# A change to a kernel

A Trainium2 kernel in Tile for eight cores. Each change is traced through the code before it is run; then its result is given, and at the end why.

## The inputs

From the reference program:

~~~python
D_MODEL = 1024
BATCH = 1
SEQ = 2048
DEPTH = 2
CTX_LEN = 256
GRID_W = 64
Q_BLOCK = 128
ROPE_THETA = 10000.0
EPS = 1e-6
A_HEAD_DIM = 128
A_HEADS = D_MODEL // (2 * A_HEAD_DIM)
A_KV_HEADS = A_HEADS // 2
A_WIDTH = A_HEADS * A_HEAD_DIM
A_KV_WIDTH = A_KV_HEADS * A_HEAD_DIM
B_HEAD_DIM = 64
B_HEADS = D_MODEL // (4 * B_HEAD_DIM)
B_QK_WIDTH = B_HEADS * 2 * B_HEAD_DIM
B_WIDTH = B_HEADS * 2 * B_HEAD_DIM
ATTN_WIDTH = A_WIDTH + B_WIDTH
KV_COLS = 2 * A_KV_WIDTH + B_QK_WIDTH + B_WIDTH
ATTN_IN_COLS = KV_COLS + A_WIDTH + B_QK_WIDTH + ATTN_WIDTH
F_GROUPS = 4
F_WIDTH = D_MODEL
F_GROUP_DIM = F_WIDTH // F_GROUPS
N_ATTN_LAYERS = (DEPTH + 1) // 2
N_FOURIER_LAYERS = DEPTH // 2
kernel_name = "hybrid_gqa_diffattn_fourier_dit"
_drawn_inputs = setup_float32
def setup_float32(seed: int = 0) -> dict:
    key = jax.random.key(0)
    ks = jax.random.split(key, 24)
    nrm = lambda k, shape: jax.random.normal(k, shape, dtype=jnp.float32)
    D = D_MODEL
    return {
        "x": nrm(ks[0], (BATCH, SEQ, D)),
        "c": nrm(ks[1], (BATCH, D)),
        "ctx": nrm(ks[2], (BATCH, CTX_LEN, D)),
        "c_ctx": nrm(ks[3], (D,)),
        "ada_w": nrm(ks[4], (DEPTH, D, 3 * D)) * (0.5 * D ** -0.5),
        "ada_b": nrm(ks[5], (DEPTH, 3 * D)) * 0.01,
        "norm_g": 1.0 + 0.02 * nrm(ks[6], (DEPTH, D)),
        "attn_in_w": nrm(ks[7], (N_ATTN_LAYERS, D, ATTN_IN_COLS)) * D ** -0.5,
        "attn_qn_g": 1.0 + 0.02 * nrm(ks[8], (N_ATTN_LAYERS, A_HEAD_DIM)),
        "attn_kn_g": 1.0 + 0.02 * nrm(ks[9], (N_ATTN_LAYERS, A_HEAD_DIM)),
        "lam_q1": 0.1 * nrm(ks[10], (N_ATTN_LAYERS, B_HEAD_DIM)),
        "lam_k1": 0.1 * nrm(ks[11], (N_ATTN_LAYERS, B_HEAD_DIM)),
        "lam_q2": 0.1 * nrm(ks[12], (N_ATTN_LAYERS, B_HEAD_DIM)),
        "lam_k2": 0.1 * nrm(ks[13], (N_ATTN_LAYERS, B_HEAD_DIM)),
        "attn_subln_g": 1.0 + 0.02 * nrm(ks[14], (N_ATTN_LAYERS, 2 * B_HEAD_DIM)),
        "attn_out_w": nrm(ks[15], (N_ATTN_LAYERS, ATTN_WIDTH, D)) * ATTN_WIDTH ** -0.5,
        "fourier_in_w": nrm(ks[16], (N_FOURIER_LAYERS, D, 2 * F_WIDTH)) * D ** -0.5,
        "fourier_out_w": nrm(ks[17], (N_FOURIER_LAYERS, F_WIDTH, D)) * F_WIDTH ** -0.5,
        "final_g": 1.0 + 0.02 * nrm(ks[18], (D,)),
    }
def setup_float32(seed=0):
    import zlib
    import numpy as np
    out = dict(_drawn_inputs(seed))
    spreads = {}
    factors = {'ctx': 4.33,
     'c_ctx': 2.81,
     'ada_b': 6.892,
     'norm_g': 8.0,
     'attn_qn_g': 8.0,
     'attn_kn_g': 8.0,
     'lam_q1': 64.0,
     'lam_k1': 4.906,
     'lam_q2': 64.0,
     'lam_k2': 43.656,
     'attn_subln_g': 31.72,
     'final_g': 8.408}
    for name, (base, spread) in spreads.items():
        noise = np.random.default_rng([zlib.crc32(name.encode()), seed]).standard_normal(out[name].shape)
        drawn = base * np.exp(spread * noise) if base else spread * noise
        out[name] = __import__('jax').numpy.asarray(drawn.astype(out[name].dtype))
    for name, factor in factors.items():
        out[name] = (out[name] * factor).astype(out[name].dtype)
    return out
def setup_inputs():
    return {k: jnp.asarray(v).astype(jnp.bfloat16) for k, v in setup_float32(0).items()}
~~~

## The kernel

This version passes the check below. Parts that the changes do not touch are left out, as marked.

~~~python
import ml_dtypes
import numpy as np
import concourse.bass as bass
import concourse.tile as tile
from concourse import mybir
from concourse.libnrt import get_dma_mask_from_physical, logical_to_physical_core_id
F32 = mybir.dt.float32
BF = mybir.dt.bfloat16
F16 = mybir.dt.float16
AF = mybir.ActivationFunctionType
OP = mybir.AluOpType
AX = mybir.AxisListType
ET = mybir.EngineType
N_CORES = 8
GROUPS = [list(range(8))]
D = 1024
SEQ = 2048
TOK = 256
EPS = 1e-6
ALL = ("core_a", "core_b", "hbm")
def input_shard_spec():
    return {
        "x": (None, ALL, None),
        "ctx": (None, ALL, None),
        "ada_w": (None, None, ALL),
        "ada_b": (None, ALL),
    }
def _rope_tables(dim):
    rows = np.repeat(np.arange(SEQ // 64, dtype=np.float32), 64)
    cols = np.tile(np.arange(64, dtype=np.float32), SEQ // 64)
    quarter = dim // 4
    inv = (10000.0 ** (-np.arange(quarter, dtype=np.float32) / quarter)).astype(np.float32)
    ang = np.stack([rows[:, None] * inv, cols[:, None] * inv], axis=1)
    c, s = np.cos(ang), np.sin(ang)
    C = np.stack([c, c], axis=2).reshape(SEQ, dim)
    S = np.stack([-s, s], axis=2).reshape(SEQ, dim)
    return C.astype(np.float32), S.astype(np.float32)
def _phys(logical):
    return int(logical_to_physical_core_id(logical, node_id_4=0, trn_type="TRN2"))
def _bf(a):
    return np.ascontiguousarray(a).astype(ml_dtypes.bfloat16)
def kernel(tc, ins, outs):
# ... lines 43 to 65 left out
    with contextlib.ExitStack() as es:
        pers = es.enter_context(tc.sbuf_pool(name="pers", bufs=1))
        work = es.enter_context(tc.sbuf_pool(name="work", bufs=2))
        dram = es.enter_context(tc.tile_pool(name="dramp", bufs=1, space=bass.MemoryType.DRAM))
        def T(shape, dt, name, pool=pers):
            return pool.tile(shape, dt, name=name)
# ... lines 72 to 79 left out
        ctx_sb = work.tile([32, D], BF, name="ctx_sb", bufs=1)
        nc.sync.dma_start(out=cvec[:, :, 0], in_=ins["c"][0, :].rearrange("(k p) -> p k", p=128))
        nc.scalar.dma_start(out=cvec[:, :, 1], in_=ins["c_ctx"][:].rearrange("(k p) -> p k", p=128))
        wpool_cm = tc.sbuf_pool(name="wproj", bufs=1)
        wpool = wpool_cm.__enter__()
        ada_w = [None, None]
        def load_ada(l):
            ada_w[l] = wpool.tile([128, 8, 384], BF, name="ada_w", tag="ada_w")
            nc.sync.dma_start(out=ada_w[l][:], in_=ins["ada_w"][l].rearrange("(k p) c -> p k c", p=128))
# ... lines 89 to 106 left out
        def wblock(parts):
            w = wpool.tile([128, 8, 512], BF, name="wblk", tag="wblk", bufs=5)
            o = 0
            for c0, n in parts:
                nc.sync.dma_start(
                    out=w[:, :, o : o + n], in_=w_in[0, :, c0 : c0 + n].rearrange("(k p) c -> p k c", p=128))
                o += n
            return w
        kvpool_cm = tc.sbuf_pool(name="kv", bufs=1, side="right")
        kvpool = kvpool_cm.__enter__()
        kT_all = kvpool.tile([128, 8, 6, 288], F16, name="kT_all")
        v_all = kvpool.tile([128, 8, 2, 6, 130], BF, name="v_all")
        vc_all = kvpool.tile([128, 2, 6, 130], BF, name="vc_all")
        kT_mine = wpool.tile([128, 6, 288], F16, name="kT_mine")
        v_mine = wpool.tile([128, 2, 6, 130], BF, name="v_mine")
        kcT = kvpool.tile([128, 6, 256], F16, name="kcT")
        vc_mine = wpool.tile([32, 6, 130], BF, name="vc_mine")
        vcD = dram.tile([256, 780], BF, name="vcD")
        qT = kvpool.tile([128, 8, 256], F16, name="qT")
# ... lines 126 to 130 left out
        def allgather(dst, src, pattern, stream):
            with tc.collective(replica_groups=GROUPS, shared_outs=[dst], sems=1, stream=stream) as cc:
                (s,) = cc.sems
                inc = cc.remote_dma_broadcast_einops(dst, src, remote_sem=s, repeat=pattern)
                cc.wait_inc(s, inc, acquire=[dst])
            return cc.last_trigger.ins
        def after_send(trigger):
            with tc.issue_after(trigger):
                return nc.gpsimd.memset(mark[:], 0.0).ins
        @contextlib.contextmanager
        def after(ins):
            traced = nc.cur_bb.bb.instructions
            n = len(traced)
            yield
            for i in traced[n:]:
                if "DMA" in type(i).__name__ and not "Remote" in type(i).__name__:
                    tc.add_manual_dep(
                        i, ins.name,
                        mybir.DependencyInfo(mybir.DependencyClass.Sync, mybir.DependencyReason.DATA))
        def alltoall(dst, src, stream):
            with tc.collective(replica_groups=GROUPS, shared_outs=[dst], sems=1, stream=stream) as cc:
                (s,) = cc.sems
                inc = cc.remote_dma_broadcast_einops(dst, src, remote_sem=s, rearrange="R p S f -> S p R f")
                cc.wait_inc(s, inc, acquire=[dst])
        def rstd_of(dst, ssq, p, n, scale):
            nc.gpsimd.tensor_scalar(dst, ssq, scale, EPS, op0=OP.mult, op1=OP.add)
            nc.gpsimd.tensor_tensor(dst, dst, mhalf[:p, :n], op=OP.pow)
        psS_cm = tc.psum_pool(name="psS", bufs=2)
        psS = psS_cm.__enter__()
        psA_cm = tc.psum_pool(name="psA", bufs=2)
        psA = psA_cm.__enter__()
        def big():
            return psA.tile([128, 512], F32, name="big", tag="big", bufs=4)
        def tp(dt=F16):
            return psA.tile([128, 8, 128], dt, name="tp", tag="tp", bufs=2)
# ... lines 166 to 170 left out
        modsD = [dram.tile([2, 3072], F32, name=f"modsD{l}") for l in range(2)]
        mods_mine = [T([2, 384], F32, f"mods_mine{l}") for l in range(2)]
        def ada(l):
            ps = big()
            for k in range(8):
                nc.tensor.matmul(ps[0:2, 0:384], silc[:, k, :], ada_w[l][:, k, :], start=k == 0, stop=k == 7)
            nc.vector.tensor_tensor(mods_mine[l][:], ps[0:2, 0:384], ada_b[:, l], op=OP.add)
            return allgather(modsD[l][:], mods_mine[l][:], "R p f -> S p (R f)", f"ada{l}")
        w_kB = wblock([(512, 512)])
        ada(0)
        hT = wpool.tile([128, 8, 288], F16, name="hT")
        ssx = T([128, 3], F32, "ssx")
        rsx = T([128, 3], F32, "rsx")
        xn = wpool.tile([128, 3, D], F16, name="xn", tag="xn")
        for t in range(3):
            src, p = (x_sb[:, t], 128) if t < 2 else (ctx_sb[:], 32)
            junk = work.tile([128, D], BF, name="junkb", bufs=1)
            nc.scalar.activation(junk[:p], src, AF.Square, accum_out=ssx[:p, t : t + 1])
            rstd_of(rsx[:p, t : t + 1], ssx[:p, t : t + 1], p, 1, 1.0 / D)
            nc.vector.tensor_scalar(xn[:p, t], src, rsx[:p, t : t + 1], None, op0=OP.mult)
        warm = psS.tile([128, 512], F32, name="warm", tag="S")
# ... lines 192 to 199 left out
        cT = psS.tile([128, 8, 32], F16, name="cT", tag="S")
# ... lines 201 to 205 left out
        for tab, gi, sc in ((tabq, 0, 128.0 ** -0.5), (tabk, 1, 1.0)):
# ... lines 207 to 222 left out
        def mod_cols(l, ncol):
            mr = T([32, 128], F32, f"mrows{l}")
            for q in range(2):
                last = nc.sync.dma_start(
                    out=mr[16 * q : 16 * q + 16, :], in_=modsD[l][q, 0:2048].rearrange("(a c) -> a c", c=128))
            ps = psS.tile([128, 512], F32, name="tpm", tag="S")
            nc.tensor.transpose(ps[:, 0:32], mr[:], ident32[0:32, 0:32])
            cols = T([128, 2, 8, 2], F32, f"cols{l}")
            v = ps[:, 0:32].rearrange("p (s a k) -> p a k s", s=2, a=2)
            nc.vector.tensor_copy(cols[:, 0], v[:, 0])
            for q in range(ncol):
                nc.vector.scalar_tensor_tensor(
                    cols[:, 1, :, q], v[:, 1, :, q], 1.0, ngc[:, l, :], op0=OP.add, op1=OP.mult
                )
            return cols, last.ins
# ... lines 238 to 252 left out
        for k in (0, 4, 1, 5, 2, 6, 3, 7):
            src = xT[k // 4].rearrange("p a b -> p (a b)")[:, (k % 4) * 256 : (k % 4 + 1) * 256]
            a, b = cols0[:, 1, k, 0:1], cols0[:, 0, k, 0:1]
            if k < 4:
                nc.vector.tensor_scalar(hT[:, k, 0:256], src, a, b, op0=OP.mult, op1=OP.add)
            else:
                nc.scalar.activation(hT[:, k, 0:256], src, AF.Identity, bias=b, scale=a)
        def proj(w, c0, n, t):
            p = 128 if t < 2 else 32
            ps = big()
            for k in range(8):
                nc.tensor.matmul(
                    ps[:p, 0:n], hT[:, k, t * 128 : t * 128 + p], w[:, k, c0 : c0 + n], start=k == 0, stop=k == 7)
            return ps
        NB = 4
        scr = wpool.tile([128, 3, 4, 128], F32, name="scr", tag="xn")
        def new_r16():
            return wpool.tile([128, 8, 128], F16, name="r16", tag="r16", bufs=5)
        def heads(ps, p, n):
            return ps[:p, 0 : n * 128].rearrange("p (h d) -> p h d", d=128)
        def part_B(r16, ps, p, t, tabB):
            pv = heads(ps, p, NB)
            if tabB is None:
                nc.vector.tensor_copy(r16[:p, :NB], pv)
                return
            t1 = scr[:, 0]
            t2 = scr[:, 1]
            nc.vector.tensor_tensor(
                t1.rearrange("p h (s d) -> p (h s) d", d=64),
                pv.rearrange("p h (s d) -> p (h s) d", d=64),
                tabB[:, t, 0].unsqueeze(1).to_broadcast([128, 2 * NB, 64]),
                op=OP.mult,
            )
            kb = pv.rearrange("p h (s a f q) -> p (h s) a f q", s=2, f=2, q=16)
            ob = t2.rearrange("p h (s a f q) -> p (h s) a f q", s=2, f=2, q=16)
            sb5 = tabB[:, t, 1].rearrange("p (a f q) -> p a f q", f=2, q=16)
            for f in range(2):
                nc.vector.tensor_tensor(
                    ob[:, :, :, f], kb[:, :, :, 1 - f],
                    sb5[:, :, f].unsqueeze(1).to_broadcast([128, 2 * NB, 2, 16]), op=OP.mult)
            nc.vector.tensor_tensor(r16[:, :NB], t1, t2, op=OP.add)
        def part_A(r16, ps, p, nA, t, tabA):
            pv = heads(ps, p, nA)
            kn = wpool.tile([128, 4, 128], F32, name="kn", tag="kn", bufs=2)
            ss = work.tile([128, 4], F32, name="ss")
            rs = work.tile([128, 4], F32, name="rs")
            junk = work.tile([128, 128], F32, name="junk2")
            for h in range(nA):
                nc.scalar.activation(junk[:p], pv[:, h], AF.Square, accum_out=ss[:p, h : h + 1])
            rstd_of(rs[:p, :nA], ss[:p, :nA], p, nA, 1.0 / 128)
            return lambda: part_A2(r16, pv, kn, rs, p, nA, t, tabA)
        def part_A2(r16, pv, kn, rs, p, nA, t, tabA):
            n = NB + nA
            if tabA is None:
                for h in range(nA):
                    nc.vector.scalar_tensor_tensor(
                        r16[:p, NB + h], pv[:, h], rs[:p, h : h + 1], gqk[:p, 1], op0=OP.mult, op1=OP.mult)
                return
            for h in range(nA):
                nc.scalar.activation(kn[:, h], pv[:, h], AF.Copy, scale=rs[:, h : h + 1])
            t1 = scr[:, 2]
            t2 = wpool.tile([128, 4, 128], F32, name="t2a", tag="t2a")
            nc.gpsimd.tensor_tensor(
                t1[:, :nA], kn[:, :nA], tabA[:, t, 0].unsqueeze(1).to_broadcast([128, nA, 128]), op=OP.mult
            )
            k5 = kn[:, :nA].rearrange("p h (a f q) -> p h a f q", f=2, q=32)
            o5 = t2[:, :nA].rearrange("p h (a f q) -> p h a f q", f=2, q=32)
            s5 = tabA[:, t, 1].rearrange("p (a f q) -> p a f q", f=2, q=32)
            for f in range(2):
                nc.gpsimd.tensor_tensor(
                    o5[:, :, :, f], k5[:, :, :, 1 - f],
                    s5[:, :, f].unsqueeze(1).to_broadcast([128, nA, 2, 32]), op=OP.mult)
            nc.gpsimd.tensor_tensor(r16[:, NB:n], t1[:, :nA], t2[:, :nA], op=OP.add)
        def transpose_heads(r16, p, h0, h1, dst):
            ps = tp(F16)
            for h in range(h0, h1):
                nc.tensor.transpose(ps[:, h, :p], r16[:p, h], ident16[:p, :p])
            nc.scalar.copy(dst[:, h0:h1], ps[:, h0:h1, :p])
        with tc.manual_schedule(engines={ET.PE, ET.Activation, ET.DVE}):
            kr = [new_r16() for t in range(3)]
            P3 = (128, 128, 32)
            def k_mm(t):
                part_B(kr[t], proj(w_kB, 0, 512, t), P3[t], t, tabkb if t < 2 else None)
                return part_A(kr[t], proj(w_A, 256, 256, t), P3[t], 2, t, tabk if t < 2 else None)
            def k_T(t, h0, h1):
                transpose_heads(kr[t], P3[t], h0, h1, kT_mine[:, :, t * 128 : t * 128 + P3[t]])
            def v_mm(t):
                dst = v_mine[:, t] if t < 2 else vc_mine[:]
                ps = proj(w_vB, 0, 512, t)
                nc.scalar.copy(dst[:, 0:4, 0:128], heads(ps, P3[t], 4))
                ps = proj(w_A, 0, 256, t)
                nc.vector.tensor_copy(dst[:, 4:6, 0:128], heads(ps, P3[t], 2))
            def mod_ctx():
                for k in range(8):
                    a, b = cols0[:, 1, k, 1:2], cols0[:, 0, k, 1:2]
                    nc.vector.tensor_scalar(hT[:, k, 256:288], cT[:, k], a, b, op0=OP.mult, op1=OP.add)
            def mm8(ps, w, t, k0=0, k1=8):
                for k in range(k0, k1):
                    nc.tensor.matmul(
                        ps[:], hT[:, k, t * 128 : (t + 1) * 128], w[:, k, :], start=k == 0, stop=k == 7)
            qr = [new_r16() for t in range(2)]
            def qB_mm(t):
                ps = psS.tile([128, 512], F32, name="qB", tag="S")
                mm8(ps, w_qB, t)
                part_B(qr[t], ps, 128, t, tabqb)
            rot0 = k_mm(0)
            mod_ctx()
            rot0()
            rot1 = k_mm(1)
            rot1()
            k_T(0, 0, 4)
            rot2 = k_mm(2)
            rot2()
            k_T(1, 0, 4)
            k_T(0, 4, 6)
            qB_mm(0)
            k_T(2, 0, 4)
            k_T(1, 4, 6)
            k_T(2, 4, 6)
            qB_mm(1)
            v_mm(0)
            v_mm(1)
            v_mm(2)
        allgather(kT_all[:].rearrange("p r h t -> p r (h t)"), kT_mine[:].rearrange("p h t -> p (h t)"),
                  "R p f -> S p R f", "k")
        nc.vector.tensor_copy(kcT[:].rearrange("p h (r t) -> p h r t", r=8),
                              kT_all[:, :, :, 256:288].rearrange("p r h t -> p h r t"))
        allgather(v_all[:].rearrange("p r t h d -> p r (t h d)"), v_mine[:].rearrange("p t h d -> p (t h d)"),
                  "R p f -> S p R f", "v")
        allgather(vcD[:], vc_mine[:].rearrange("p h d -> p (h d)"), "R p f -> S (R p) f", "vc")
        ada(1)
        nc.sync.dma_start(out=vc_all[:].rearrange("p t h d -> p t (h d)"),
                          in_=vcD[:].rearrange("(t p) f -> p t f", p=128))
        sublnf = T([128, 128], F32, "sublnf")
        nc.vector.tensor_scalar(sublnf[:], subg[:], 0.5 * (1.0 - 0.2), None, op0=OP.mult)
        gB = [(False, h, (h, h)) for h in range(4)]
        gA = [(True, 4 + j, (4 + 2 * j, 5 + 2 * j)) for j in range(2)]
        groups = [gB[0], gA[0], gB[1], gA[1], gB[2], gB[3]]
        def q_op(g, u, cols):
            isA, kv, qh = g
            if isA:
                return qT[:, qh[u], cols]
            return qT[64 * u : 64 * u + 64, qh[u], cols]
        def k_rows(g, u):
            return slice(0, 128) if g[0] else slice(64 * u, 64 * u + 64)
        mx_of, mrow_of = {}, {}
        def s_chunk(gi, t, ch, between=None):
            g = groups[gi]
            n = 512 if ch < 4 else 256
            if (gi, t) not in mx_of:
                mx_of[gi, t] = work.tile([128, 2, 5], F32, name="mx", bufs=6)
            pss = [psS.tile([128, 512], F32, name="S", tag="S") for u in range(2)]
            for u in range(2):
                r = k_rows(g, u)
                lhs = q_op(g, u, slice(t * 128, (t + 1) * 128))
                if ch < 4:
                    rhs = kT_all[r, 2 * ch : 2 * ch + 2, g[1], 0:256]
                else:
                    rhs = kcT[r, g[1], :]
                nc.tensor.matmul(pss[u][:, :n], lhs, rhs, start=True, stop=True)
            for u in range(2):
                nc.vector.tensor_reduce(mx_of[gi, t][:, u, ch : ch + 1], pss[u][:, :n], axis=AX.X, op=OP.max)
                if between:
                    between()
        mm_of = {}
        def m_max(gi, t):
            mm_of[gi, t] = work.tile([128, 2], BF, name="mm", bufs=4)
            nc.vector.tensor_reduce(mm_of[gi, t][:], mx_of[gi, t][:], axis=AX.X, op=OP.max)
        def m_rows(gi, t):
            ps = psS.tile([128, 2, 128], F32, name="mps", tag="S")
            for u in range(2):
                nc.tensor.matmul(
                    ps[:, u], mm_of[gi, t][:, u : u + 1].to_broadcast([128, 128]), identb[:], start=True, stop=True)
            if gi not in mrow_of:
                mrow_of[gi] = work.tile([128, 512], BF, name="mrow")
            nc.vector.tensor_scalar(
                mrow_of[gi][:].rearrange("p (u t c) -> p u t c", u=2, t=2)[:, :, t], ps[:], -1.0, None, op0=OP.mult)
        chunks = [(g, t, ch) for g in range(6) for t in range(2) for ch in range(5)]
        with tc.manual_schedule(engines={ET.PE, ET.Activation, ET.DVE}):
            qps = [None, None]
            gps = [None, None]
            qa2 = [None, None]
            def q_A(t, k0, k1):
                if k0 == 0:
                    qps[t] = big()
                mm8(qps[t], w_qA, t, k0, k1)
                if k1 == 8:
                    qa2[t] = part_A(qr[t], qps[t], 128, 4, t, tabq)
            def q_T(t, h0):
                transpose_heads(qr[t], 128, h0, h0 + 4, qT[:, :, t * 128 : (t + 1) * 128])
            def gate(t, half, k0, k1):
                cs = slice(512 * half, 512 * half + 512)
                if k0 == 0:
                    gps[t] = big()
                ps = gps[t]
                mm8(ps, w_g[half], t, k0, k1)
                if k1 == 8:
                    th = work.tile([128, 512], F32, name="junk")
                    nc.scalar.activation(th[:], ps[:], AF.Tanh, scale=0.5)
                    nc.scalar.copy(gs[:, t, cs], ps[:])
                    nc.gpsimd.tensor_tensor(th[:], th[:], gs[:, t, cs], op=OP.mult)
                    nc.gpsimd.tensor_tensor(gs[:, t, cs], gs[:, t, cs], th[:], op=OP.add)
                if half == 1 and k1 == 8:
                    gB_ = gs[:, t, 512:1024].rearrange("p (h d) -> p h d", d=128)
                    nc.gpsimd.tensor_tensor(
                        gB_, gB_, sublnf[:].unsqueeze(1).to_broadcast([128, 4, 128]), op=OP.mult)
            q_T(0, 0)
            fill = [lambda k=k: q_A(0, k, k + 2) for k in (0, 2, 4, 6)]
            fill += [lambda k=k: q_A(1, k, k + 2) for k in (0, 2, 4, 6)]
            fill[4] = lambda: (q_T(1, 0), q_A(1, 0, 2))
            fill[5] = lambda: (qa2[0](), q_A(1, 2, 4))
            for t in range(2):
                fill += [lambda t=t, h=h, k=k: gate(t, h, k, k + 2) for h in range(2) for k in (0, 2, 4, 6)]
            fill.insert(13, lambda: qa2[1]())
            fill.insert(19, lambda: q_T(0, 4))
            fill.insert(26, lambda: q_T(1, 4))
            def between():
                if fill:
                    fill.pop(0)()
            for c in chunks[:14]:
                s_chunk(*c, between=between)
                if c[0] == 0 and c[2] == 4:
                    m_max(0, c[1])
                    m_rows(0, c[1])
            while fill:
                between()
            cols1, _ = mod_cols(1, 1)
        lam2 = T([128, 2], F32, "lam2")
        lamj = T([128, 64], F32, "lamj")
        neglam = T([128, 1], F32, "neglam")
        for i in range(2):
            nc.vector.tensor_tensor_reduce(
                lamj[:], lamv[:, 2 * i], lamv[:, 2 * i + 1], 1.0, 0.0, OP.mult, OP.add, lam2[:, i : i + 1]
            )
        nc.scalar.activation(lam2[:], lam2[:], AF.Exp)
        nc.vector.scalar_tensor_tensor(neglam[:], lam2[:, 1:2], -0.2, lam2[:, 0:1], op0=OP.add, op1=OP.subtract)
        psA_cm.__exit__(None, None, None)
        wpool_cm.__exit__(None, None, None)
        w2_cm = tc.sbuf_pool(name="w2", bufs=1, reuse_waits="tile")
        w2 = w2_cm.__enter__()
        psB_cm = tc.psum_pool(name="psB", bufs=1, reuse_waits="tile")
        psB = psB_cm.__enter__()
        def k_tile(g, u, pr, i):
            r = k_rows(g, u)
            if pr < 8:
                return kT_all[r, pr, g[1], i * 128 : (i + 1) * 128]
            return kcT[r, g[1], i * 128 : (i + 1) * 128]
        def v_tile(g, pr, i):
            if pr < 8:
                return v_all[:, pr, i, g[1], 0:129]
            return vc_all[:, i, g[1], 0:129]
        st_of = {}
        def sel_round(gi, pr):
            g = groups[gi]
            mr = mrow_of[gi]
            ps = [psB.tile([128, 512], F32, name=f"ST{b}", tag=f"ST{b}", bufs=2) for b in range(2)]
            st_of[gi, pr] = ps
            for b in range(2):
                r = slice(64 * b, 64 * b + 64)
                rhs = mr[r, :] if g[0] else mr[r, b * 256 : (b + 1) * 256].unsqueeze(1).to_broadcast([64, 2, 256])
                nc.tensor.matmul(ps[b][:], selB[r], rhs, start=True, stop=False)
        def st_round(gi, pr):
            g = groups[gi]
            ps = st_of.pop((gi, pr))
            if g[0]:
                for i in range(2):
                    nc.tensor.matmul(
                        ps[i][:], k_tile(g, 0, pr, i), qT[:, g[2][0] : g[2][0] + 2, :].rearrange("p h t -> p (h t)"),
                        start=False, stop=True)
            else:
                for i in range(2):
                    for u in range(2):
                        nc.tensor.matmul(
                            ps[u][:, i * 256 : (i + 1) * 256], k_tile(g, u, pr, i), q_op(g, u, slice(0, 256)),
                            start=False, stop=i == 1)
            pt = [work.tile([128, 512], BF, name=f"PT{b}", bufs=4) for b in range(2)]
            for b in range(2):
                nc.scalar.activation(pt[b][:], ps[b][:], AF.Exp)
            return pt
        def pv_round(gi, pr, pt, U):
            g = groups[gi]
            for a in range(2):
                for b in range(2):
                    i, u = (a, b) if g[0] else (b, a)
                    for t in range(2):
                        nc.tensor.matmul(
                            U[u][:, t * 129 : (t + 1) * 129],
                            pt[a][:, b * 256 + t * 128 : b * 256 + (t + 1) * 128],
                            v_tile(g, pr, i),
                            start=pr == 0 and i == 0 and t == 0,
                            stop=pr == 8 and i == 1 and t == 1,
                        )
        def fold_gate(eng, w, l, k):
            return eng.tensor_tensor(w[:, k], w[:, k], gbc[:, l], op=OP.mult).ins
        def og_transpose(t, k0, k1, ps=None):
            if ps is None:
                ps = psS.tile([128, 8, 128], BF, name="ogp", tag="S")
            for k in range(k0, k1):
                nc.tensor.transpose(ps[:, k], og[:, t, k * 128 : (k + 1) * 128], identb[:])
            dst, src = ogT[:, k0:k1, t * 128 : (t + 1) * 128], ps[:, k0:k1]
            if t == 0:
                nc.vector.tensor_copy(dst, src)
            else:
                nc.scalar.copy(dst, src)
        def post_last(gi, U):
            c = 512 + groups[gi][1] * 128
            uv = [U[u][:, 0:258].rearrange("p (t c) -> p t c", t=2) for u in range(2)]
            rl = [work.tile([128, 2], F32, name=f"rl{u}") for u in range(2)]
            o = work.tile([128, 2, 128], F32, name="ob")
            sq = work.tile([128, 2, 128], F32, name="obsq")
            vs = work.tile([128, 2], F32, name="obv")
            for u in range(2):
                nc.vector.reciprocal(rl[u][:], uv[u][:, :, 128])
            for t in range(2):
                nc.scalar.activation(o[:, t], uv[0][:, t, 0:128], AF.Copy, scale=rl[0][:, t : t + 1])
            nc.vector.tensor_scalar(rl[1][:], rl[1][:], neglam[:, 0:1], None, op0=OP.mult)
            for t in range(2):
                nc.vector.scalar_tensor_tensor(
                    o[:, t], uv[1][:, t, 0:128], rl[1][:, t : t + 1], o[:, t], op0=OP.mult, op1=OP.add)
                nc.scalar.activation(
                    sq[:, t], o[:, t], AF.Square, scale=128.0 ** -0.5, accum_out=vs[:, t : t + 1])
            nc.vector.tensor_scalar(vs[:], vs[:], EPS, None, op0=OP.add)
            nc.gpsimd.tensor_tensor(vs[:], vs[:], mhalf[:, 0:2], op=OP.pow)
            for t in range(2):
                nc.vector.scalar_tensor_tensor(
                    og[:, t, c : c + 128], o[:, t], vs[:, t : t + 1], gs[:, t, c : c + 128], op0=OP.mult, op1=OP.mult)
        def post(gi, U):
            g = groups[gi]
            us = work.tile([128, 2, 258], F32, name="us")
            nc.scalar.copy(us[:, 0], U[0][:, 0:258])
            nc.vector.tensor_copy(us[:, 1], U[1][:, 0:258])
            uv = us[:].rearrange("p u (t c) -> p u t c", t=2)
            rl = work.tile([128, 2, 2], F32, name="rl")
            nc.vector.reciprocal(rl[:], uv[:, :, :, 128])
            if g[0]:
                nc.gpsimd.tensor_scalar(rl[:], rl[:], 0.5, None, op0=OP.mult)
                for u in range(2):
                    c = (g[2][u] - 4) * 128
                    for t in range(2):
                        uo = uv[:, u, t, 0:128]
                        nc.gpsimd.tensor_scalar(uo, uo, rl[:, u, t : t + 1], None, op0=OP.mult)
                        nc.gpsimd.tensor_tensor(og[:, t, c : c + 128], uo, gs[:, t, c : c + 128], op=OP.mult)
            else:
                c = 512 + g[1] * 128
                nc.gpsimd.tensor_scalar(rl[:, 1], rl[:, 1], neglam[:, 0:1], None, op0=OP.mult)
                o = work.tile([128, 2, 128], F32, name="ob")
                sq = work.tile([128, 2, 128], F32, name="obsq")
                vs = work.tile([128, 2], F32, name="obv")
                for t in range(2):
                    nc.gpsimd.tensor_scalar(o[:, t], uv[:, 0, t, 0:128], rl[:, 0, t : t + 1], None, op0=OP.mult)
                    nc.gpsimd.tensor_scalar(
                        uv[:, 1, t, 0:128], uv[:, 1, t, 0:128], rl[:, 1, t : t + 1], None, op0=OP.mult)
                    nc.gpsimd.tensor_tensor(o[:, t], o[:, t], uv[:, 1, t, 0:128], op=OP.add)
                def rest():
                    for t in range(2):
                        nc.scalar.activation(sq[:, t], o[:, t], AF.Square, accum_out=vs[:, t : t + 1])
                    rstd_of(vs[:], vs[:], 128, 2, 1.0 / 128)
                    for t in range(2):
                        nc.gpsimd.tensor_scalar(o[:, t], o[:, t], vs[:, t : t + 1], None, op0=OP.mult)
                        nc.gpsimd.tensor_tensor(og[:, t, c : c + 128], o[:, t], gs[:, t, c : c + 128], op=OP.mult)
                later.append(rest)
        later = []
        rowq = []
        rounds = [(g, pr) for g in range(6) for pr in range(9)]
        todo = list(chunks[14:])
        pts, U_of = {}, {}
        with tc.manual_schedule(engines={ET.PE, ET.Activation, ET.DVE, ET.Pool}):
            def s_next():
                c = todo.pop(0)
                s_chunk(*c)
                if c[2] == 4:
                    m_max(c[0], c[1])
                    rowq.append(c[:2])
            def pv(i):
                gi, pr = rounds[i]
                if pr == 0:
                    U_of[gi] = [psB.tile([128, 512], F32, name=f"U{u}", tag=f"U{u}") for u in range(2)]
                pv_round(gi, pr, pts.pop(i), U_of[gi])
                if i == 0:
                    with after(nc.cur_bb.bb.instructions[-1]):
                        load_second()
                if 14 <= i < 46 and i % 4 == 2:
                    fold_gate(nc.gpsimd, wo, 0, (i - 14) // 4)
                if pr == 4 and later:
                    later.pop()()
                if gi == 5 and pr in (6, 7):
                    og_transpose(pr - 6, 0, 7)
                if pr == 8:
                    (post if gi < 4 else post_last)(gi, U_of[gi])
            wo = w2.tile([128, 8, D], BF, name="wo", tag="wo")
            wfi = w2.tile([128, 8, 2 * D], BF, name="wfi", tag="wfi")
            gbc = w2.tile([128, 2, D], F32, name="gbc")
            tabn = w2.tile([128, 4, 4, 2, 512], BF, name="tabn")
            dgt = w2.tile([128, 2, 512], BF, name="dgt")
            def load_second():
                nc.sync.dma_start(out=wo[:], in_=w_out[0].rearrange("(k p) c -> p k c", p=128))
                for l in range(2):
                    nc.sync.dma_start(out=gbc[:, l], in_=modsD[l][0, 2048:3072].partition_broadcast(128))
                nc.sync.dma_start(out=wfi[:], in_=wf_in[0].rearrange("(k p) c -> p k c", p=128))
                nc.sync.dma_start(out=dgt[:], in_=dftg_t[:].rearrange("(k p) c -> p k c", p=128))
                nc.sync.dma_start(out=tabn[:], in_=dftn_t[:].rearrange("(i p) r a k -> p i r a k", p=128))
            for b in range(28):
                i = 2 * b
                want = min(len(todo), max(0, int(2.3 * (b + 1)) - (46 - len(todo)))) if b < 27 else 0
                if want > 1:
                    s_next()
                    want -= 1
                if b < 27:
                    for j in (i, i + 1):
                        sel_round(*rounds[j])
                    for j in (i, i + 1):
                        pts[j] = st_round(*rounds[j])
                crosses = 0 < b and rounds[i - 1][1] == 0
                if crosses:
                    pv(i - 2)
                for _ in range(want):
                    s_next()
                if 0 < b:
                    if not crosses:
                        pv(i - 2)
                    pv(i - 1)
                while rowq:
                    m_rows(*rowq.pop(0))
        psB_cm.__exit__(None, None, None)
        psS_cm.__exit__(None, None, None)
        kvpool_cm.__exit__(None, None, None)
        l1_cm = tc.sbuf_pool(name="l1", bufs=1, reuse_waits="tile", side="right")
        l1 = l1_cm.__enter__()
        def L(shape, dt, name, tag=None):
            return l1.tile(shape, dt, name=name, tag=tag or name)
        psT_cm = tc.psum_pool(name="psT", bufs=1, reuse_waits="tile")
        psT = psT_cm.__enter__()
        psC_cm = tc.psum_pool(name="psC", bufs=1, reuse_waits="tile")
        psC = psC_cm.__enter__()
        def cbig():
            return psC.tile([128, 512], F32, name="cbig", tag="cbig", bufs=6)
        def ctp():
            return psT.tile([128, 8, 128], BF, name="ctp", tag="ctp", bufs=2)
        def pair():
            return [cbig(), cbig()]
        def mean_square(ps, ss, rs):
            for c in range(2):
                junk = work.tile([128, 512], F32, name="junk")
                nc.scalar.activation(
                    junk[:], ps[c][:], AF.Square, scale=D ** -0.5, accum_out=ss[:, c : c + 1])
            nc.vector.scalar_tensor_tensor(rs, ss[:, 0:1], EPS, ss[:, 1:2], op0=OP.add, op1=OP.add)
            return nc.gpsimd.tensor_tensor(rs, rs, mhalf[:, 0:1], op=OP.pow).ins
        x1h = L([128, 2, D], BF, "x1h")
        ss1 = L([128, 2, 3], F32, "ss1")
        xn1 = L([128, 2, D], BF, "xn1")
        h1T = [L([128, 8, 128], BF, f"h1T{t}") for t in range(2)]
        uT = [L([128, 8, 128], BF, f"uT{t}") for t in range(2)]
        abs_ = [L([128, 8, 256], BF, f"abs{t}") for t in range(2)]
        abr = [L([128, 8, 256], BF, f"abr{t}") for t in range(2)]
        gT = L([128, 8, TOK], BF, "gT")
        powered = []
        def norm(t, ps):
            powered.append(mean_square(ps, ss1[:, t, 0:2], ss1[:, t, 2:3]))
            rs = ss1[:, t, 2:3]
            nc.vector.tensor_scalar(xn1[:, t, 0:512], ps[0][:], rs, None, op0=OP.mult)
            nc.scalar.activation(xn1[:, t, 512:1024], ps[1][:], AF.Copy, scale=rs)
        def mod(t):
            pt = [ctp(), ctp()]
            for k in range(8):
                nc.tensor.transpose(pt[k // 4][:, k % 4], xn1[:, t, k * 128 : (k + 1) * 128], identb[:])
            for k in (0, 4, 1, 5, 2, 6, 3, 7):
                a, b = cols1[:, 1, k, 0:1], cols1[:, 0, k, 0:1]
                dst, src = h1T[t][:, k], pt[k // 4][:, k % 4]
                if k < 4:
                    nc.vector.tensor_scalar(dst, src, a, b, op0=OP.mult, op1=OP.add)
                else:
                    nc.scalar.activation(dst, src, AF.Identity, bias=b, scale=a)
        def keep_x1(t):
            nc.scalar.copy(x1h[:, t, 0:512], cb[t][0][:])
            nc.vector.tensor_copy(x1h[:, t, 512:1024], cb[t][1][:])
        def u_mm(t):
            ps = pair()
            for ct in range(8):
                for k in range(8):
                    nc.tensor.matmul(
                        ps[ct // 4][:, (ct % 4) * 128 : (ct % 4 + 1) * 128], wfi[:, k, ct * 128 : (ct + 1) * 128], h1T[t][:, k],
                        start=k == 0, stop=k == 7)
            return ps
        def u_out(t, ps):
            nc.scalar.copy(uT[t][:, 0:4].rearrange("p c t -> p (c t)"), ps[0][:])
            nc.vector.tensor_copy(uT[t][:, 4:8].rearrange("p c t -> p (c t)"), ps[1][:])
        def dft_g(t):
            for gp in range(2):
                ps = pair()
                for q in range(2):
                    g = gp * 2 + q
                    for k in range(2):
                        nc.tensor.matmul(
                            ps[q][:], uT[t][:, 2 * g + k], dgt[:, k, :],
                            start=k == 0, stop=k == 1)
                for q in range(2):
                    g = gp * 2 + q
                    src = ps[q][:].rearrange("p (a s c) -> p a s c", a=2, s=2)
                    dst = abs_[t][:, 2 * g : 2 * g + 2].rearrange("p s (a c) -> p a s c", a=2)
                    if q == 0:
                        nc.vector.tensor_copy(dst, src)
                    else:
                        nc.scalar.copy(dst, src)
            alltoall(abr[t][:], abs_[t][:], f"ab{t}")
        def g_proj(q):
            ps = cbig()
            for cc_ in range(2):
                ct = q * 2 + cc_
                for t in range(2):
                    for k in range(8):
                        nc.tensor.matmul(
                            ps[:, cc_ * 256 + t * 128 : cc_ * 256 + (t + 1) * 128],
                            wfi[:, k, D + ct * 128 : D + (ct + 1) * 128], h1T[t][:, k],
                            start=k == 0, stop=k == 7)
            th = work.tile([128, 512], F32, name="junk")
            nc.scalar.activation(th[:], ps[:], AF.Tanh, scale=0.5)
            nc.vector.scalar_tensor_tensor(
                gT[:, q * 2 : q * 2 + 2, :].rearrange("p c t -> p (c t)"), th[:], 1.0, ps[:],
                op0=OP.add, op1=OP.mult)
        def radix4(t, eng):
            X = abr[t][:].rearrange("p (m i) (a c) -> p m i a c", m=4, a=2)
            e_, o_, d_, f_ = (L([128, 2, 2, 128], BF, f"{nm}{t}", tag=f"{nm}_") for nm in "eodf")
            z = zr[t]
            eng.tensor_tensor(d_[:], X[:, 0], X[:, 2], op=OP.subtract)
            eng.tensor_tensor(f_[:], X[:, 1], X[:, 3], op=OP.subtract)
            nc.vector.tensor_tensor(e_[:], X[:, 0], X[:, 2], op=OP.add)
            nc.vector.tensor_tensor(o_[:], X[:, 1], X[:, 3], op=OP.add)
            nc.vector.tensor_tensor(z[:, 0], e_[:], o_[:], op=OP.add)
            nc.vector.tensor_tensor(z[:, 2], e_[:], o_[:], op=OP.subtract)
            nc.vector.tensor_tensor(z[:, 1, :, 0], d_[:, :, 0], f_[:, :, 1], op=OP.subtract)
            nc.vector.tensor_tensor(z[:, 1, :, 1], d_[:, :, 1], f_[:, :, 0], op=OP.add)
            nc.vector.tensor_tensor(z[:, 3, :, 0], d_[:, :, 0], f_[:, :, 1], op=OP.add)
            nc.vector.tensor_tensor(z[:, 3, :, 1], d_[:, :, 1], f_[:, :, 0], op=OP.subtract)
        fs = [L([128, 8, 32, 4], BF, f"fs{t}") for t in range(2)]
        fg = [L([128, 8, 128], BF, f"fg{t}") for t in range(2)]
        ns = {}
        def dft_n(t, tt):
            if t not in ns:
                ns[t] = pair()
            ps = ns[t]
            for r in (0, 2, 1, 3):
                for i in range(2):
                    for a in range(2):
                        nc.tensor.matmul(
                            ps[r // 2][:, (r % 2) * 256 : (r % 2 + 1) * 256], zr[tt][:, r, i, a],
                            tabn[:, 2 * i + tt, r, a, t * 256 : (t + 1) * 256],
                            start=tt == 0 and r % 2 == 0 and i == 0 and a == 0,
                            stop=tt == 1 and r % 2 == 1 and i == 1 and a == 1)
        def dft_out(t):
            for r in (0, 2):
                dst = fs[t][:].rearrange("p d j r -> p r (d j)")[:, r : r + 2]
                src = ns[t][r // 2][:].rearrange("p (r c) -> p r c", r=2)
                if r == 0:
                    nc.scalar.mul(dst, src, 0.5 / SEQ ** 0.5)
                else:
                    nc.vector.tensor_scalar(dst, src, 0.5 / SEQ ** 0.5, None, op0=OP.mult)
            alltoall(fr[t][:], fs[t][:].rearrange("p d j r -> p d (j r)"), f"f{t}")
        def gate_f(t, h):
            ks = slice(4 * h, 4 * h + 4)
            nc.vector.tensor_tensor(fg[t][:, ks], fr[t][:, ks], gT[:, ks, t * 128 : (t + 1) * 128], op=OP.mult)
        with tc.manual_schedule(engines={ET.PE, ET.Activation, ET.DVE}):
            cb = [pair() for t in range(2)]
            def cb_mm(t, c, k0, k1):
                cs = slice(c * 512, (c + 1) * 512)
                if k0 == 0:
                    nc.tensor.matmul(cb[t][c][:], identb[:], x_sb[:, t, cs], start=True, stop=False)
                for k in range(k0, k1):
                    nc.tensor.matmul(
                        cb[t][c][:], ogT[:, k, t * 128 : (t + 1) * 128], wo[:, k, cs], start=False, stop=k == 7)
# ... lines 822 to 829 left out
            wfo = w2.tile([128, 8, D], BF, name="wfo", tag="wo")
# ... lines 831 to 835 left out
            for k in range(4):
                f = fold_gate(nc.gpsimd, wfo, 1, k)
                tc.add_manual_dep(f, powered[1].name, mybir.DependencyInfo(
# ... lines 839 to 870 left out
        oE = w2.tile([128, 2, 2, 8, 512], BF, name="oE", tag="wfi")
        ov = out[0].rearrange("(r t p) (c d) -> t c p r d", t=2, p=128, c=2)
        with tc.collective(replica_groups=GROUPS, shared_outs=[oE[:]], sems=4, stream="o") as cc:
# ... lines 874 to 894 left out
            for t in range(2):
                for c in range(2):
                    cs = slice(c * 512, (c + 1) * 512)
                    for arm in tc.SwitchCoreId(engines=[ET.Pool, ET.SP], n=128):
# ... lines 899 to 901 left out
                        if me != 0:
                            cc.remote_dma(
                                oE[:, t, c, me], o16[:, t, cs], remote_sem=sem, pid=root % 8,
                                routing_id=arm.pa.rid,
                                dma_engine_mask=get_dma_mask_from_physical(_phys(arm.logical), root))
                        else:
                            if t == 0 and c == 0:
                                cc.wait_entry_barrier(synchronizes=[oE[:]])
                            inc = sum(
# ... lines 911 to 920 left out
~~~

## The check

Each version is built for the chip and then run in the instruction-level simulator with its race detector on. The run must end, and the outputs must be finite and agree with the reference within bounds. A version can fail by a data race, a semaphore race, a deadlock, NaN or inf, wrong values, a read of memory that it has not written, or a refusal by the build. The simulator fills memory that was never written with NaN and refuses most reads of bytes that still belong to an earlier tile. Tile gives a tile its slot at its first write; tiles of one tag take their slots in the order in which the code first writes them, while other ready work may be reordered; a deadlock over slots is found when the kernel is built.

## Change 1, to the kernel above

~~~diff
--- before.py
+++ after.py
@@ -424,9 +424,10 @@
                 nc.tensor.matmul(
                     ps[:, u], mm_of[gi, t][:, u : u + 1].to_broadcast([128, 128]), identb[:], start=True, stop=True)
             if gi not in mrow_of:
-                mrow_of[gi] = work.tile([128, 512], BF, name="mrow")
+                mrow_of[gi] = work.tile([128, 512], BF, name="mrow", bufs=3)
             nc.vector.tensor_scalar(
                 mrow_of[gi][:].rearrange("p (u t c) -> p u t c", u=2, t=2)[:, :, t], ps[:], -1.0, None, op0=OP.mult)
+        LEAD = 18
         chunks = [(g, t, ch) for g in range(6) for t in range(2) for ch in range(5)]
         with tc.manual_schedule(engines={ET.PE, ET.Activation, ET.DVE}):
             qps = [None, None]
@@ -469,11 +470,11 @@
             def between():
                 if fill:
                     fill.pop(0)()
-            for c in chunks[:14]:
+            for c in chunks[:LEAD]:
                 s_chunk(*c, between=between)
-                if c[0] == 0 and c[2] == 4:
-                    m_max(0, c[1])
-                    m_rows(0, c[1])
+                if c[2] == 4:
+                    m_max(c[0], c[1])
+                    m_rows(c[0], c[1])
             while fill:
                 between()
             cols1, _ = mod_cols(1, 1)
@@ -614,7 +615,7 @@
         later = []
         rowq = []
         rounds = [(g, pr) for g in range(6) for pr in range(9)]
-        todo = list(chunks[14:])
+        todo = list(chunks[LEAD:])
         pts, U_of = {}, {}
         with tc.manual_schedule(engines={ET.PE, ET.Activation, ET.DVE, ET.Pool}):
             def s_next():
@@ -653,19 +654,17 @@
                 nc.sync.dma_start(out=tabn[:], in_=dftn_t[:].rearrange("(i p) r a k -> p i r a k", p=128))
             for b in range(28):
                 i = 2 * b
-                want = min(len(todo), max(0, int(2.3 * (b + 1)) - (46 - len(todo)))) if b < 27 else 0
-                if want > 1:
+                if todo:
                     s_next()
-                    want -= 1
+                crosses = 0 < b and rounds[i - 1][1] == 0
+                if crosses:
+                    pv(i - 2)
                 if b < 27:
                     for j in (i, i + 1):
                         sel_round(*rounds[j])
                     for j in (i, i + 1):
                         pts[j] = st_round(*rounds[j])
-                crosses = 0 < b and rounds[i - 1][1] == 0
-                if crosses:
-                    pv(i - 2)
-                for _ in range(want):
+                if todo:
                     s_next()
                 if 0 < b:
                     if not crosses:
~~~

### Trace

1. The hunks, in order.
 - `m_rows`: tag `mrow` in pool `work` goes from that pool's `bufs=2` to `bufs=3`; each tile is [128, 512] BF, 1024 bytes per partition.
 - `LEAD = 18` is a new Python constant.
 - The lead loop takes 18 chunks, not 14, and runs `m_max`/`m_rows` at any `c[2] == 4`. It touches tags `mx`, `mm`, `mrow` and the PSUM tag `S`.
 - `todo` starts at chunk 18.
 - In the round loop, up to two `s_next()` per trip replace the computed `want`, and the `crosses` pv moves ahead of `sel_round`/`st_round`. It touches tags `S`, `ST0/1`, `U0/1` and `PT0/1`.

2. Lead contents. Ten chunks make one group, so chunks 0-9 are group 0, 10-14 are (1,0), and 15-17 are (1,1) with ch 0-2. `c[2] == 4` holds at chunks 4, 9 and 14, which gives `m_rows(0,0)`, `m_rows(0,1)` and `m_rows(1,0)`. `mx_of[1,1]` has three of its five columns written when the lead ends. Does anything read it early? `m_max(1,1)` runs only on ch 4, which is chunk 19, taken from `todo`. Both dicts persist, so the same tile is completed.

3. Do chunks 14-17 have their queries? Group 1 is A with heads 4 and 5, and `q_op` reads `qT[:, qh[u], cols]`. `fill` has 4+4+16 = 24 entries, plus three inserts, so 27. Index 19 is `q_T(0,4)` and index 26 is `q_T(1,4)`. `s_chunk` calls `between()` twice, so chunk n pops 2n and 2n+1. Index 19 pops in chunk 9, before chunk 10 reads t=0. Index 26 pops in chunk 13, before chunk 15 reads t=1. Each `q_T` writes four heads from its h0, so heads 4-7 are written. After chunk 13 `between` finds `fill` empty and does nothing. The suspicion of an unwritten qT closes on `fill.insert(26, lambda: q_T(1, 4))`.

4. The work order on `S` (two banks) in the lead. Chunk 14 issues two matmuls into both slots, then two reduces on DVE, then `m_max` on DVE. `m_rows` then takes one slot, freed by a reduce already ahead on DVE. Its `tensor_scalar` on DVE reads `ps` and frees it, and chunk 15 takes the next slots. Every PE wait for an `S` slot points to a DVE instruction earlier in DVE's order, and every DVE wait on an `S` tile to an earlier PE matmul. `mod_cols(1, 1)` follows in the same rotation, with its transpose and copies. No cycle.

5. Supply of maxima in the round loop. `todo` holds 42 chunks, two per trip, so chunk 18+j goes in trip b = j//2 and the list ends at b = 20. `m_rows` runs at the end of the trip, through `while rowq`.
 - Group 1: chunk 19, j=1, b=0; first `sel_round` is round 9 in b=4.
 - Group 2: chunk 29, j=11, b=5; round 18, b=9.
 - Group 3: chunk 39, j=21, b=10; round 27, b=13.
 - Group 4: chunk 49, j=31, b=15; round 36, b=18.
 - Group 5: chunk 59, j=41, b=20; round 45, b=22.
 Group 0 was finished in the lead. So both halves of each `mrow_of[gi]` are written before `sel_round` reads `mr[r, :]`. `mrow_of[gi]` also exists by then, so no KeyError arises.

6. `mrow` slots, three of them. Group 3's tile is first written at `m_rows(3,0)`: chunk 34, j=16, b=8. It takes group 0's slot, last read by round 8 in b=4. Group 4: chunk 44, j=26, b=13; group 1's last read is round 17, b=8. Group 5: chunk 54, j=36, b=18; group 2's last read is round 26, b=13. Each reuse follows its last reader in program order, so the DVE wait points backward on PE.

7. `mx` (6 slots) and `mm` (4 slots). At most one `mx` is being filled, and `m_max` drains it right after its ch 4; the seventh first write comes long after. Each `mm` is read by `m_rows` in the same trip. In one trip two chunks can complete at most one t, so `rowq` holds one entry. No pressure.

8. The moved pv. `rounds[i-1][1] == 0` with i even gives i = 10, 28, 46 (b = 5, 14, 23), so pv(8), pv(26), pv(44), all pr 8. Do its operands exist that early? `pts[i-2]` was made in trip b-1 by `st_round`. In trip 5, PE now runs: S matmuls, PV of round 8, ST of rounds 10 and 11, S matmuls, PV of round 9.
 `post(0)` puts `nc.scalar.copy(us[:, 0], ...)` before the Exp of round 10 on ACT. That copy waits for PV 8 on PE, which waits for Exp 8, already earlier on ACT. DVE's U[1] copy waits for PV 8 too, and the second chunk's reduces come after it. No backward edge appears.

9. U slots, one each. Round 9's pv allocates new U0/U1 and must wait for `post(0)`'s two copies. The ACT copy now comes earlier in the ACT order, and both are still before pv(9). For i = 46, `post_last(4, U)` reads U directly: ACT copies wait on DVE's reciprocal, and the last DVE `scalar_tensor_tensor` waits on Pool's pow. Pool's earlier work is `fold_gate` (a DMA wait) and earlier posts; pv order is unchanged, so Pool's order is unchanged. `todo` is empty by b=21, so no reduce stands behind it.

10. ST and PT slots. Tag ST0 has two slots; `sel_round` for i and i+1 reuse those of i-2 and i-1, freed by Exps issued in trip b-1. PT tags have four slots: st_round(i) reuses PT of i-4, read by pv(i-4) in trip b-1. pv(i-2) earlier only frees sooner.

11. Same bank sharing: `sel_round` has `start=True, stop=False` over the whole 512 columns, then ST accumulates with start=False. Does the added S work or moved PV share that bank? Each tile is a whole bank of 2 KiB: S 2 + ST 4 + U 2 = 8. The Trainium skill's PSUM page says `first_mm` clears only the bank containing the output, so an interleaved start elsewhere cannot disturb it.

12. Other edges. `load_second` still fires in pv(0) at b=1, where `instructions[-1]` is the PV matmul since nothing follows `pv_round`. At b=27, rounds[53][1] is 8, so `crosses` is false and pv(52), pv(53) run. `og_transpose(…, 0, 7)` at rounds 51 and 52 reads og columns up to 896, group 4's end; `post_last(4)` precedes at b=23. Its `S` tile finds both slots drained.

13. Space. Growth is 1024 bytes per partition in a pool that lives throughout. Omitted lines hold several persistent tiles, so a full total cannot be formed.

14. Finding. The riskiest new access is the lead's t=1 read of `qT` heads 4 and 5 at chunk 15, closed by fill index 26 popping in chunk 13. The moved PV and the `mrow` rotation both point backward on every queue. No value changes, since chunk maxima are the same. The remaining doubt is the 1 KiB of SBUF, which the printed lines cannot settle. The forecast is a pass.

Verdict before the run: it passes the check (chance of passing: 88 in 100).

### Result

The version passed the check.

## Why change 1 passed

A near version deadlocked:

~~~text
concourse.bass_interp.DeadlockException: Deadlock detected!
Tile mrow_1098 (needed by I-1099, InstTensorScalarPtr from kernel.py::428) is waiting for a slot of tag 'mrow' (without tag= or offset=, a tile's tag is its name) of pool 'work' (bufs=2); all of that tag's slots are held by mrow_684, mrow_833.
Tile S_1101 (needed by I-1103, InstMatmult from kernel.py::412) is waiting for a slot of tag 'S' (without tag= or offset=, a tile's tag is its name) of pool 'psS' (bufs=2); all of that tag's slots are held by S_1100, mps_1095.
[cut]
~~~

From that version to this one:

~~~diff
--- before.py
+++ after.py
@@ -425,5 +425,5 @@
                     ps[:, u], mm_of[gi, t][:, u : u + 1].to_broadcast([128, 128]), identb[:], start=True, stop=True)
             if gi not in mrow_of:
-                mrow_of[gi] = work.tile([128, 512], BF, name="mrow")
+                mrow_of[gi] = work.tile([128, 512], BF, name="mrow", bufs=3)
             nc.vector.tensor_scalar(
                 mrow_of[gi][:].rearrange("p (u t c) -> p u t c", u=2, t=2)[:, :, t], ps[:], -1.0, None, op0=OP.mult)
~~~

The place that could break is `mrow`: `LEAD = 18` moves group 1's first `m_rows` into the lead, so groups 0 and 1 both hold a tile before the rounds begin. Group 2's first maximum row then comes from chunk 24, the seventh in `todo`, hence at the end of trip b=3. Group 0's tile is still needed by `sel_round` of round 8, which runs only in b=4.

With three slots, group 2 takes a free one. Group 3 comes at b=8, group 4 at b=13 and group 5 at b=18; the tiles they replace are last read at b=4, 8 and 13.

The near version kept two slots. Its message shows `mrow_1098` waiting while both are held: by these counts group 2's tile behind those of groups 0 and 1. The message also shows `S_1101` waiting while `S_1100` and `mps_1095` hold both `S` slots. The stuck DVE `tensor_scalar` is what reads that `mps`. The waiting `I-1103` is the second score matmul of the first `s_next()` of b=4, and round 8's `sel_round` behind it on PE never frees group 0's tile.

The kernel before the change needed only two: its `want` pacing put chunk 24 in b=4, after that `sel_round`. The deciding rule, that a tile waits at its first write for a slot, comes from the message.

On a chip. No chip run of this version is shown, and a pass in the simulator leaves that open.

The trace in hindsight. The forecast was right. Step 6 decided it: it walks the three `mrow` slots and finds every replaced tile's last reader earlier in program order, and the near version's message names that tag. Step 5 supplies the counts it rests on. Step 14 ranks the lead's `qT` read at chunk 15 as riskiest, yet the place where the near version broke is the `mrow` rotation, which the step names only afterwards, together with the moved PV. Step 13 left the extra 1024 bytes open because left-out lines hold other tiles; the pass settles that they fit.

To carry over. When a change computes per-group tiles further ahead of their readers, count for each tag the trip of each new first write against the trip of the last read of the tile it replaces. If the write comes first, check whether the engine that must issue that read can be blocked behind the waiting write.
